# Feed-forward pipeline rework: two leading tiles at the start, a merged last down-projection with borrowed weight space, and an interleaved final normalisation

A Trainium2 kernel in Tile, reviewed for correctness before it was run.

## The reference

~~~python
import jax, jax.numpy as jnp
from jax import lax
import numpy as np
D_MODEL = 1024
BATCH = 1
SEQ = 1024
DEPTH = 1
DEC_BATCH = 1
DEC_SEQ = 64
PAST_LEN = 512
CHUNK = 64
QBLOCK = 128
D_FF = 2816
MLA_HEADS = 8
MLA_Q_LORA = 256
MLA_KV_LORA = 128
MLA_NOPE = 64
MLA_ROPE = 32
MLA_V = 64
SB_HEADS = 8
SB_DIM = 64
MIX_WIDTH = MLA_HEADS * MLA_V + SB_HEADS * SB_DIM
IN_WIDTH = MLA_Q_LORA + MLA_KV_LORA + MLA_ROPE + 3 * SB_HEADS * SB_DIM
MLA_SCALE = (MLA_NOPE + MLA_ROPE) ** -0.5
SB_SCALE = SB_DIM ** -0.5
ROPE_THETA = 10000.0
EPS = 1e-6
kernel_name = 'hybrid_mla_stickbreak_macaron_stream_step'
def rmsnorm(x, g):
    xf = x.astype(jnp.float32)
    y = xf * lax.rsqrt(jnp.mean(xf * xf, axis=-1, keepdims=True) + EPS)
    return (y * g.astype(jnp.float32)).astype(x.dtype)
def swiglu(x, w_gate, w_up, w_down):
    return (jax.nn.silu(x @ w_gate) * (x @ w_up)) @ w_down
def rope(x, pos):
    half = MLA_ROPE // 2
    inv_freq = ROPE_THETA ** (-jnp.arange(half, dtype=jnp.float32) / half)
    ang = pos.astype(jnp.float32)[:, None] * inv_freq[None, :]
    cos = jnp.cos(ang)[None, :, None, :]
    sin = jnp.sin(ang)[None, :, None, :]
    xf = x.astype(jnp.float32)
    x1, x2 = xf[..., :half], xf[..., half:]
    return jnp.concatenate([x1 * cos - x2 * sin, x1 * sin + x2 * cos], axis=-1).astype(x.dtype)
def sweep_query_blocks(fn, q_pos, *qs):
    nq = q_pos.shape[0]
    blk = QBLOCK if nq % QBLOCK == 0 else nq
    nb = nq // blk
    def split(a):
        return jnp.moveaxis(a.reshape(a.shape[0], nb, blk, *a.shape[2:]), 1, 0)
    out = lax.map(lambda a: fn(*a), (q_pos.reshape(nb, blk),) + tuple(split(a) for a in qs))
    out = jnp.moveaxis(out, 0, 1)
    return out.reshape(out.shape[0], nq, *out.shape[3:])
def mla_block(qp, q_lat, q_rope, latent, krope, k_pos):
    s = (jnp.einsum('bqhc,bkc->bhqk', q_lat, latent, preferred_element_type=jnp.float32)
         + jnp.einsum('bqhr,bkr->bhqk', q_rope, krope, preferred_element_type=jnp.float32)) * MLA_SCALE
    visible = (k_pos[None, :] // CHUNK) <= (qp[:, None] // CHUNK)
    s = jnp.where(visible[None, None], s, -jnp.inf)
    p = jax.nn.softmax(s, axis=-1).astype(latent.dtype)
    return jnp.einsum('bhqk,bkc->bqhc', p, latent)
def sb_block(qp, q, k, v, k_pos):
    z = jnp.einsum('bqhd,bkhd->bhqk', q, k, preferred_element_type=jnp.float32) * SB_SCALE
    before = (k_pos[None, :] < qp[:, None])[None, None]
    log_beta = jax.nn.log_sigmoid(z)
    log_rest = jnp.where(before, jax.nn.log_sigmoid(-z), 0.0)
    tail = lax.cumsum(log_rest, axis=3, reverse=True) - log_rest
    a = jnp.where(before, jnp.exp(log_beta + tail), 0.0).astype(v.dtype)
    return jnp.einsum('bhqk,bkhd->bqhd', a, v)
def token_mix(u, pos, past_latent, past_krope, past_k, past_v,
              w_in, g_q, w_uq, g_kv, w_uk, w_uv, g_mla_out, g_sb_out, w_out):
    B, S, _ = u.shape
    sbw = SB_HEADS * SB_DIM
    i1 = MLA_Q_LORA
    i2 = i1 + MLA_KV_LORA
    i3 = i2 + MLA_ROPE
    c_q, c_kv, k_r, q_sb, k_sb, v_sb = jnp.split(u @ w_in, [i1, i2, i3, i3 + sbw, i3 + 2 * sbw], axis=-1)
    q = jnp.einsum('bsc,chd->bshd', rmsnorm(c_q, g_q), w_uq)
    q_rope = rope(q[..., MLA_NOPE:], pos)
    q_lat = jnp.einsum('bshd,chd->bshc', q[..., :MLA_NOPE], w_uk)
    latent_new = rmsnorm(c_kv, g_kv)
    krope_new = rope(k_r[:, :, None, :], pos)[:, :, 0, :]
    q_sb = q_sb.reshape(B, S, SB_HEADS, SB_DIM)
    k_new = k_sb.reshape(B, S, SB_HEADS, SB_DIM)
    v_new = v_sb.reshape(B, S, SB_HEADS, SB_DIM)
    if past_latent is None:
        latent, krope, keys, vals, k_pos = latent_new, krope_new, k_new, v_new, pos
    else:
        n_past = past_latent.shape[1]
        latent = jnp.concatenate([past_latent, latent_new], axis=1)
        krope = jnp.concatenate([past_krope, krope_new], axis=1)
        keys = jnp.concatenate([past_k, k_new], axis=1)
        vals = jnp.concatenate([past_v, v_new], axis=1)
        k_pos = jnp.concatenate([jnp.arange(n_past, dtype=pos.dtype), pos])
    o_lat = sweep_query_blocks(lambda qp, ql, qr: mla_block(qp, ql, qr, latent, krope, k_pos), pos, q_lat, q_rope)
    o_mla = jnp.einsum('bshc,chd->bshd', o_lat, w_uv)
    o_sb = sweep_query_blocks(lambda qp, qq: sb_block(qp, qq, keys, vals, k_pos), pos, q_sb)
    o = jnp.concatenate([rmsnorm(o_mla, g_mla_out).reshape(B, S, MLA_HEADS * MLA_V),
                         rmsnorm(o_sb, g_sb_out).reshape(B, S, SB_HEADS * SB_DIM)], axis=-1)
    return o @ w_out, (latent_new, krope_new, k_new, v_new)
def encoder_layer(x, pos, past_latent, past_krope, past_k, past_v,
                  g_pre_ff1, w_gate1, w_up1, w_down1, g_post_ff1,
                  g_pre_mix, w_in, g_q, w_uq, g_kv, w_uk, w_uv, g_mla_out, g_sb_out, w_out, g_post_mix,
                  g_pre_ff2, w_gate2, w_up2, w_down2, g_post_ff2, g_final):
    h = x + 0.5 * rmsnorm(swiglu(rmsnorm(x, g_pre_ff1), w_gate1, w_up1, w_down1), g_post_ff1)
    m, rows = token_mix(rmsnorm(h, g_pre_mix), pos, past_latent, past_krope, past_k, past_v,
                        w_in, g_q, w_uq, g_kv, w_uk, w_uv, g_mla_out, g_sb_out, w_out)
    h = h + rmsnorm(m, g_post_mix)
    h = h + 0.5 * rmsnorm(swiglu(rmsnorm(h, g_pre_ff2), w_gate2, w_up2, w_down2), g_post_ff2)
    return rmsnorm(h, g_final), rows
def setup_inputs(seed: int = 0) -> dict:
    key = jax.random.key(seed)
    ks = iter(jax.random.split(key, 40))
    L = DEPTH
    def nrm(shape, fan_in):
        return jax.random.normal(next(ks), shape, jnp.float32) * fan_in ** -0.5
    def gain(shape):
        return 1.0 + 0.05 * jax.random.normal(next(ks), shape, jnp.float32)
    def unit(shape):
        return jax.random.normal(next(ks), shape, jnp.float32)
    return {
        'x_prompt': unit((BATCH, SEQ, D_MODEL)),
        'x_sample': unit((DEC_BATCH, DEC_SEQ, D_MODEL)),
        'cache_mla_latent': unit((L, DEC_BATCH, PAST_LEN, MLA_KV_LORA)),
        'cache_mla_krope': unit((L, DEC_BATCH, PAST_LEN, MLA_ROPE)),
        'cache_sb_k': unit((L, DEC_BATCH, PAST_LEN, SB_HEADS, SB_DIM)),
        'cache_sb_v': unit((L, DEC_BATCH, PAST_LEN, SB_HEADS, SB_DIM)),
        'g_pre_ff1': gain((L, D_MODEL)),
        'w_gate1': nrm((L, D_MODEL, D_FF), D_MODEL),
        'w_up1': nrm((L, D_MODEL, D_FF), D_MODEL),
        'w_down1': nrm((L, D_FF, D_MODEL), D_FF),
        'g_post_ff1': gain((L, D_MODEL)),
        'g_pre_mix': gain((L, D_MODEL)),
        'w_in': nrm((L, D_MODEL, IN_WIDTH), D_MODEL),
        'g_q': gain((L, MLA_Q_LORA)),
        'w_uq': nrm((L, MLA_Q_LORA, MLA_HEADS, MLA_NOPE + MLA_ROPE), MLA_Q_LORA),
        'g_kv': gain((L, MLA_KV_LORA)),
        'w_uk': nrm((L, MLA_KV_LORA, MLA_HEADS, MLA_NOPE), MLA_KV_LORA),
        'w_uv': nrm((L, MLA_KV_LORA, MLA_HEADS, MLA_V), MLA_KV_LORA),
        'g_mla_out': gain((L, MLA_HEADS, MLA_V)),
        'g_sb_out': gain((L, SB_HEADS, SB_DIM)),
        'w_out': nrm((L, MIX_WIDTH, D_MODEL), MIX_WIDTH),
        'g_post_mix': gain((L, D_MODEL)),
        'g_pre_ff2': gain((L, D_MODEL)),
        'w_gate2': nrm((L, D_MODEL, D_FF), D_MODEL),
        'w_up2': nrm((L, D_MODEL, D_FF), D_MODEL),
        'w_down2': nrm((L, D_FF, D_MODEL), D_FF),
        'g_post_ff2': gain((L, D_MODEL)),
        'g_final': gain((L, D_MODEL)),
    }
def reference(x_prompt, x_sample, cache_mla_latent, cache_mla_krope, cache_sb_k, cache_sb_v,
              g_pre_ff1, w_gate1, w_up1, w_down1, g_post_ff1,
              g_pre_mix, w_in, g_q, w_uq, g_kv, w_uk, w_uv, g_mla_out, g_sb_out, w_out, g_post_mix,
              g_pre_ff2, w_gate2, w_up2, w_down2, g_post_ff2, g_final):
    weights = (g_pre_ff1, w_gate1, w_up1, w_down1, g_post_ff1,
               g_pre_mix, w_in, g_q, w_uq, g_kv, w_uk, w_uv, g_mla_out, g_sb_out, w_out, g_post_mix,
               g_pre_ff2, w_gate2, w_up2, w_down2, g_post_ff2, g_final)
    pos_p = jnp.arange(x_prompt.shape[1], dtype=jnp.int32)
    pos_s = cache_mla_latent.shape[2] + jnp.arange(x_sample.shape[1], dtype=jnp.int32)
    hp, hs = x_prompt, x_sample
    rows_p, rows_s = [], []
    for l in range(DEPTH):
        wl = [w[l] for w in weights]
        hp, rp = encoder_layer(hp, pos_p, None, None, None, None, *wl)
        hs, rs = encoder_layer(hs, pos_s, cache_mla_latent[l], cache_mla_krope[l],
                               cache_sb_k[l], cache_sb_v[l], *wl)
        rows_p.append(rp)
        rows_s.append(rs)
    def stack(rows, i):
        return jnp.stack([r[i] for r in rows])
    return (hp, hs,
            stack(rows_p, 0), stack(rows_p, 1), stack(rows_p, 2), stack(rows_p, 3),
            stack(rows_s, 0), stack(rows_s, 1), stack(rows_s, 2), stack(rows_s, 3))
_drawn_inputs = setup_inputs
def setup_inputs(seed=0):
    import zlib
    import numpy as np
    out = dict(_drawn_inputs(seed))
    spreads = {}
    factors = {'g_post_ff2': 3.513}
    for name, (base, spread) in spreads.items():
        noise = np.random.default_rng([zlib.crc32(name.encode()), seed]).standard_normal(out[name].shape)
        drawn = base * np.exp(spread * noise) if base else spread * noise
        out[name] = __import__('jax').numpy.asarray(drawn.astype(out[name].dtype))
    for name, factor in factors.items():
        out[name] = (out[name] * factor).astype(out[name].dtype)
    return out
~~~

## The kernel before

This version passed the check below.

Parts that the change does not touch are left out, as marked.

~~~python
from contextlib import ExitStack
import numpy as np
import concourse.bass as bass
import concourse.tile as tile
from concourse import mybir
F32 = mybir.dt.float32
F32R = mybir.dt.float32r
AF = mybir.ActivationFunctionType
ALU = mybir.AluOpType
AX = mybir.AxisListType
PSUM = bass.MemoryType.PSUM
DRAM = bass.MemoryType.DRAM
P = 128
D = 1024
KT = D // P
H = KT // 2
SEQ = 1024
DEC = 64
PAST = 512
NTOK = SEQ + DEC
NKEY = SEQ + PAST + DEC
DFF = 2816
FT = DFF // P
HEADS = 8
HD = 64
EPS = 1e-6
BIG = 1e30
MLA_SCALE = 96 ** -0.5
SB_SCALE = 64 ** -0.5
GAINS = ["pre1", "post1", "premix", "postmix", "pre2", "post2", "final"]
G1 = (0, 576, 288)
G2 = (576, 512, 512)
GROUP = 4
AHEAD = 4.0
RING = 6
SLACK = 1.15
EARLY = 3
EASE = 0.8
LATE = 3.0
CACHED = 1.3
BLOCKED = object()
def f(ap):
    return ap.bitcast(F32)
class Layer:
    def __init__(self, tc, ctx, a):
        self.tc, self.nc, self.a = tc, tc.nc, a
        nc = self.nc
        self.const = ctx.enter_context(tc.tile_pool(name="const", bufs=1))
        nc.scalar.preload_act_table_set("natural_log_exp_and_others")
# ... lines 50 to 53 left out
        self.filler = iter(())
        self.mixed = False
        self.psf = ctx.enter_context(tc.tile_pool(name="psf", bufs=3, space=PSUM))
        self.psa = ctx.enter_context(tc.tile_pool(name="psa", bufs=1, space=PSUM))
        self.dram = ctx.enter_context(tc.tile_pool(name="dram", bufs=1, space=DRAM))
        c = self.const
        def load(name, shape, dt=F32):
            t = c.tile(list(shape), dt, name="c_" + name)
            nc.sync.dma_start(t, a[name])
            return t
        self.ones = c.tile([P, P], F32, name="ones")
        nc.vector.memset(self.ones, 1.0)
        self.eps = c.tile([P, 1], F32, name="eps")
        nc.vector.memset(self.eps, EPS)
        self.one = self.ones[:, 0:1]
        self.load = load
        def scratch(name, shape):
            return self.dram.tile(list(shape), F32, name=name)
        self.h1 = [scratch(f"h1_{g}", [P, KT, T]) for g, (_, T, _) in enumerate((G1, G2))]
        self.h2 = scratch("h2", [P, KT, G1[1]])
        self.o_s = [scratch(f"o_{g}", [D, T]) for g, (_, T, _) in enumerate((G1, G2))]
        self.qm = [scratch(f"qm_{g}", [HEADS, P, T]) for g, (_, T, _) in enumerate((G1, G2))]
        self.qs = [scratch(f"qs_{g}", [512, T]) for g, (_, T, _) in enumerate((G1, G2))]
        self.kn = [scratch(f"kn_{g}", [512, T]) for g, T in enumerate((576, 512, 512))]
        self.kr = [scratch(f"kr_{g}", [32, T]) for g, T in enumerate((576, 512, 512))]
        self.ks = [scratch(f"ks_{g}", [512, T]) for g, T in enumerate((576, 512, 512))]
        self.vm = [scratch(f"vm_{g}", [T, 512]) for g, T in enumerate((576, 512, 512))]
        self.vs = [scratch(f"vs_{g}", [T, 512]) for g, T in enumerate((576, 512, 512))]
    def load_gains(self):
        nc = self.nc
        self.gains = self.load("gains", [P, len(GAINS) * KT])
        for n in ("post1", "post2"):
            i = GAINS.index(n) * KT
            nc.vector.tensor_scalar(self.gains[:, i:i + KT], self.gains[:, i:i + KT], 0.5, None, op0=ALU.mult)
    def late(self):
        nc, a = self.nc, self.a
# ... lines 90 to 94 left out
        nc.sync.dma_start(self.kr[2], a["c_kr"])
        nc.sync.dma_start(self.ks[2], a["c_k"])
        nc.sync.dma_start(self.vs[2], a["c_v"])
    def gain(self, name, kt):
        i = GAINS.index(name) * KT + kt
        return self.gains[:, i:i + 1]
    def split(self, hi, lo, scale=None, x=None):
        nc = self.nc
        if x is None:
            x = f(lo)
        if scale is None:
            nc.scalar.copy(hi, x)
            nc.vector.tensor_tensor(lo, x, f(hi), op=ALU.subtract)
        else:
            nc.scalar.activation(hi, x, AF.Copy, scale=scale)
            nc.vector.scalar_tensor_tensor(lo, x, scale, f(hi), op0=ALU.mult, op1=ALU.subtract)
    def mul(self, out, lhsT, rhs, start, stop):
        n = 1
        for d in out.shape[1:]:
# ... lines 114 to 119 left out
    def turn_over(self, out, x, ident):
        self.clock += 0.11
        self.nc.tensor.transpose(out, x, ident)
    def run(self, steps):
        for _ in steps:
            pass
# ... lines 126 to 130 left out
    def done(self, t):
        self.wait(t - AHEAD)
        return t
    def mm3(self, out, whi, wlo, xhi, xlo, first, last):
        mm = self.mul
        mm(out, lhsT=whi, rhs=xhi, start=first, stop=False)
        mm(out, lhsT=whi, rhs=xlo, start=False, stop=False)
        mm(out, lhsT=wlo, rhs=xhi, start=False, stop=last)
    def steps(self, out, whi, wlo, xhi, xlo, first, last):
        for w, x in ((whi, xhi), (whi, xlo), (wlo, xhi)):
            self.mul(out, lhsT=w, rhs=x, start=first and w is whi and x is xhi, stop=last and w is wlo)
            yield True
    def bank_f(self):
        return self.psf.tile([P, 512], F32, name="f")
    def bank_m(self):
# ... lines 146 to 149 left out
        t = self.psa.tile([P, 2, 512] if self.turn == 3 else [P, 512], F32, name="vtts"[self.turn],
# ... lines 151 to 155 left out
    def evict(self, n):
        self.busy = max(self.busy, self.clock) + SLACK * (n / 960 + 0.15)
        self.free[self.turn] = self.busy + 0.3
    def square(self, tmp, acc, x, first):
        nc = self.nc
        if first:
            nc.scalar.activation(acc, x, AF.Square)
        else:
            sq = tmp()
            nc.scalar.activation(sq, x, AF.Square)
            nc.vector.tensor_tensor(acc, acc, sq, op=ALU.add)
    def rsqrt(self, bank, acc, T, width, r):
        nc = self.nc
        C = T if T <= 512 else T // 2
        for c0 in range(0, T, C):
            ps = bank()
            self.mul(ps[:, :C], lhsT=self.ones, rhs=acc[:, c0:c0 + C], start=True, stop=True)
            nc.scalar.activation(r[:, c0:c0 + C], ps[:, :C], AF.Ln, bias=self.eps, scale=1.0 / width)
            if bank == self.bank_m:
                self.evict(C)
            nc.scalar.activation(r[:, c0:c0 + C], r[:, c0:c0 + C], AF.Exp, scale=-0.5)
    def rms_pe(self, tmp, bank, tiles, T, r):
        nc = self.nc
        ps = bank()[:, :T]
        for k, x in enumerate(tiles):
            sq = tmp()
            nc.scalar.activation(sq, x, AF.Square)
            self.mul(ps, lhsT=self.ones, rhs=sq, start=k == 0, stop=k == len(tiles) - 1)
        nc.scalar.activation(r, ps, AF.Ln, bias=self.eps, scale=1.0 / D)
        nc.scalar.activation(r, r, AF.Exp, scale=-0.5)
    def rms(self, tmp, bank, tiles, T, width, r=None, at=None):
        acc = tmp()
        t = self.clock + 0.5
        for i, x in enumerate(tiles):
            self.square(tmp, acc, x, i == 0)
            t = max(t, at[i] if at else 0.0) + SLACK * (T / 960 + 0.15)
            self.done(t)
        r = acc if r is None else r
        self.wait(t + 1.0)
        self.rsqrt(bank, acc, T, width, r)
        self.at_r = self.clock + 0.4 + 2 * SLACK * (T / 1200 + 0.25)
        return r
    def scaled(self, tmp, src, name, r, hi, lo, ks=range(KT), pace=True):
        t, at = max(self.at_r, self.clock), []
        T = hi.shape[2]
        for k in ks:
            x = tmp()
            self.nc.vector.scalar_tensor_tensor(x, src(k), self.gain(name, k), r, op0=ALU.mult, op1=ALU.mult)
            self.split(hi[:, k, :], lo[:, k, :], x=x)
            t += SLACK * (2 * T / 960 + 0.3)
            at.append(t + 0.5)
            if pace:
                self.done(t)
        return at
    def residual(self, x, y, name, k, r, res):
        nc = self.nc
        if res is not None:
            nc.sync.dma_start(x, res)
        nc.vector.scalar_tensor_tensor(y, y, self.gain(name, k), r, op0=ALU.mult, op1=ALU.mult)
        nc.vector.tensor_tensor(y, y, x, op=ALU.add)
    def weight(self, pool, src):
        there, self.there = self.there, self.clock + 5.0
        lo = pool.tile([P, 1024], F32R, name="wl")
        hi = pool.tile([P, 1024], F32R, name="wh")
        for c in (0, 512):
            raw = pool.tile([P, 512], F32, name="wr")
            self.nc.sync.dma_start(raw, src[:, c:c + 512])
            self.split(hi[:, c:c + 512], lo[:, c:c + 512], x=raw)
        self.wait(there)
        return hi, lo
    def unit(self, pool, src):
        lo = pool.tile([P, 512], F32R, name="wl")
        hi = pool.tile([P, 512], F32R, name="wh")
        raw = pool.tile([P, 512], F32, name="wr")
        self.nc.sync.dma_start(raw, src)
        self.split(hi, lo, x=raw)
        return hi, lo
    def ffn(self, pool, tmp, n, g, xhi, xlo, y, end=None, tail=None):
        nc, a = self.nc, self.a
        _, T, C = g
        wg, wu, wd = a[f"wg{n}"], a[f"wu{n}"], a[f"wd{n}"]
        pend = []
        def units(src):
            return [self.unit(pool, src[:, i:i + 512]) for i in (0, 512)]
        def product(part, ws, first, dt, c0, C):
            ps = self.bank_f()
            ks = slice(dt % H * P, dt % H * P + P)
            for i, ((wh, wl), (_, hh, hl)) in enumerate(zip(ws, part)):
                yield from self.steps(ps[:, :C], wh[:, ks], wl[:, ks], hh[:, c0:c0 + C], hl[:, c0:c0 + C],
                                      i == 0, i == len(part) - 1)
            yy = y[:, dt, c0:c0 + C]
            if first:
                nc.scalar.copy(yy, ps[:, :C])
            else:
                nc.vector.tensor_tensor(yy, ps[:, :C], yy, op=ALU.add)
        def down(part, first):
            for half in range(2):
                ws = [self.unit(pool, wd[mi][:, half * 512:half * 512 + 512]) for mi, _, _ in part]
                for dt in range(half * H, half * H + H):
                    for c0 in range(0, T, C):
                        yield from product(part, ws, first, dt, c0, C)
        def down_last(part, step, beside):
            ws = [[self.unit(pool, wd[mi][:, half * 512:half * 512 + 512]) for mi, _, _ in part] for half in range(2)]
            if step:
                order = [(dt, c0, step) for c0 in range(0, T, step) for dt in range(KT)]
            else:
                order = [(dt, c0, C) for dt in range(KT) for c0 in range(0, T, C)]
            for dt, c0, n in order:
                for _ in product(part, ws[dt // H], False, dt, c0, n):
                    yield True
                next(beside, None)
        for m in range(0, FT, GROUP):
            part = []
            for mi in range(m, min(m + GROUP, FT)):
                if mi == m + 1 and pend:
                    yield from down(pend.pop(0), m == GROUP)
                gw = units(wg[mi])
                uw = units(wu[mi])
                hh = pool.tile([P, T], F32R, name="hh")
                hl = pool.tile([P, T], F32R, name="hl")
                for c0 in range(0, T, C):
                    cs = slice(c0, c0 + C)
                    pg = self.bank_f()
                    pu = self.bank_f()
                    for ps, ws in ((pg, gw), (pu, uw)):
                        for k in range(KT):
                            wh, wl = ws[k // H]
                            ks = slice(k % H * P, k % H * P + P)
                            yield from self.steps(ps[:, :C], wh[:, ks], wl[:, ks], xhi[:, k, cs], xlo[:, k, cs],
                                                  k == 0, k == KT - 1)
                    s = tmp()[:, :C]
                    nc.scalar.activation(s, pg[:, :C], AF.Exp, scale=-1.0)
                    nc.scalar.activation(s, s, AF.Ln, bias=self.one)
                    nc.scalar.activation(s, s, AF.Exp, scale=-1.0)
                    nc.vector.tensor_tensor(s, pg[:, :C], s, op=ALU.mult)
                    nc.vector.tensor_tensor(s, pu[:, :C], s, op=ALU.mult)
                    self.split(hh[:, cs], hl[:, cs], x=s)
                part.append((mi, hh, hl))
            pend.append(part)
        while end and not self.mixed:
            yield BLOCKED
        end = end() if end else iter(())
        yield from down_last(pend.pop(0), tail, end)
        self.run(end)
    def project(self, gi, g, hi, lo, pool, ev, tmp, at):
        nc, a = self.nc, self.a
        t0, T, C = g
        nt = [(i, min(P, T - i)) for i in range(0, T, P)]
        def tok_proj(wh, wl, m, kts, xh, xl, cs, c):
            ps = self.bank_m()
            for k in range(kts):
                self.wait(at[k])
                self.mm3(ps[:m, :c], wh[:, k * m:k * m + m], wl[:, k * m:k * m + m],
                         xh(k, cs), xl(k, cs), k == 0, k == kts - 1)
            return ps
        uh = lambda k, cs: hi[:, k, cs]
        ul = lambda k, cs: lo[:, k, cs]
        cq = [tmp() for m in range(2)]
        cql = ev.tile([P, 2, T], F32R, name="ll")
        cqh = ev.tile([P, 2, T], F32R, name="lh")
        for m in range(2):
            wh, wl = self.weight(pool, a["win"][m])
            for c0 in range(0, T, C):
                cs = slice(c0, c0 + C)
                ps = tok_proj(wh, wl, P, KT, uh, ul, cs, C)
                nc.scalar.copy(cq[m][:, cs], ps[:, :C])
                self.evict(C)
        r = self.rms(tmp, self.bank_m, cq, T, 256)
        for m in range(2):
            nc.vector.scalar_tensor_tensor(cq[m], cq[m], self.small[:, m:m + 1], r, op0=ALU.mult, op1=ALU.mult)
            self.split(cqh[:, m, :], cql[:, m, :], x=cq[m])
        there = self.at_r + SLACK * 2 * (2.2 * T / 960 + 0.4)
        tab = ev.tile([P, T], F32, name="tab")
        nc.sync.dma_start(tab, a["cq"][:, t0:t0 + T])
        wh, wl = self.weight(pool, a["wkr"])
        kro = tmp()[0:32]
        kr2 = tmp()
        for c0 in range(0, T, C):
            cs = slice(c0, c0 + C)
            ps = tok_proj(wh, wl, P, KT, uh, ul, cs, C)
            nc.vector.tensor_tensor(kro[:, cs], ps[64:96, :C], tab[64:96, cs], op=ALU.mult)
            nc.vector.tensor_tensor(kr2[0:32, cs], ps[96:128, :C], tab[96:128, cs], op=ALU.mult)
            self.evict(2 * C)
        nc.vector.tensor_tensor(kro, kro, kr2[0:32], op=ALU.add)
        nc.sync.dma_start(a["o_kr"][:, t0:t0 + T], kro)
        nc.sync.dma_start(self.kr[gi], kro)
        def stick_proj(m):
            wh, wl = self.weight(pool, a["win"][3 + m])
            e = tmp()
            for c0 in range(0, T, C):
                cs = slice(c0, c0 + C)
                ps = tok_proj(wh, wl, P, KT, uh, ul, cs, C)
                nc.any.tensor_copy(e[:, cs], ps[:, :C])
                self.evict(C)
            rows = slice((m % 4) * P, (m % 4) * P + P)
            if m < 4:
                nc.sync.dma_start(self.qs[gi][rows], e)
            else:
                nc.sync.dma_start(self.ks[gi][rows], e)
                nc.sync.dma_start(a["o_k"][rows, t0:t0 + T], e)
        for m in range(4):
            stick_proj(m)
        for m in range(2):
            wh, wl = self.weight(pool, a["wuq"][m])
            self.wait(there)
            for h in range(4):
                e = tmp()
                for c0 in range(0, T, C):
                    cs = slice(c0, c0 + C)
                    ps = self.bank_m()
                    for k in range(2):
                        ws = slice((k * 4 + h) * P, (k * 4 + h) * P + P)
                        self.mm3(ps[:, :C], wh[:, ws], wl[:, ws], cqh[:, k, cs], cql[:, k, cs], k == 0, k == 1)
                    nc.vector.tensor_tensor(e[:, cs], ps[:, :C], tab[:, cs], op=ALU.mult)
                    self.evict(C)
                nc.sync.dma_start(self.qm[gi][4 * m + h], e)
        lal = ev.tile([P, 2, T], F32R, name="ll")[:, 0, :]
        lah = ev.tile([P, 2, T], F32R, name="lh")[:, 0, :]
# ... lines 374 to 407 left out
    def cached(self, pool, ev, tmp):
        nc, a = self.nc, self.a
        wh, wl = self.weight(pool, a["wukv"])
        cal = ev.tile([P, PAST], F32R, name="ll")
        cah = ev.tile([P, PAST], F32R, name="lh")
# ... lines 413 to 416 left out
        self.latent_kv(ev, tmp, wh, wl, cah, cal, PAST, PAST, 2)
    def latent_kv(self, ev, tmp, wh, wl, lah, lal, T, C, si):
        nc = self.nc
        for m in range(4):
# ... lines 421 to 444 left out
    def load_keys(self, pool, kind, h, parts):
        nc = self.nc
        lo = pool.tile([P, self.keys], F32R, name="kl", bufs=self.ahead)
        hi = pool.tile([P, self.keys], F32R, name="kh", bufs=self.ahead)
# ... lines 449 to 463 left out
    def load_values(self, pool, pair, parts):
        nc = self.nc
        v = pool.tile([P, -(-self.keys // P), 2, 2, HD], F32R, name="v")
# ... lines 467 to 484 left out
    def scores(self, ops, n):
        nh = 1 if n <= 512 else 2
        w = max(n // nh, 256)
        if nh == 2 or not self.odd:
            self.bank_s = self.psa.tile([P, 2, 512], F32, name="s")
# ... lines 490 to 496 left out
    def stick(self, pool, ps, nh, w, n, mask):
        nc = self.nc
        a = pool.tile([P, self.keys], F32, name="a", bufs=RING - (self.keys > 576))
# ... lines 500 to 502 left out
        if flat:
            zs = pool.tile([P, self.keys], F32, name="z", bufs=1)
# ... lines 505 to 526 left out
    def soft(self, pool, ps, nh, w, n, mask, total):
        nc = self.nc
        a = pool.tile([P, self.keys], F32, name="a", bufs=RING - (self.keys > 576))
# ... lines 530 to 532 left out
        mx = pool.tile([P, 1], F32, name="mx")
# ... lines 534 to 550 left out
    def weighted(self, pool, ab, v, h, tiles, o, par, then):
        nc = self.nc
        yield self.free[0]
        pv = self.psa.tile([P, 512], F32, name="v")
        def turned(j):
            tr = self.psa.tile([P, 4, P], F32, name="t", bufs=2)
            ph = pool.tile([P, 4, P], F32R, name="ph")
            pl = pool.tile([P, 4, P], F32R, name="pl")
# ... lines 559 to 569 left out
            return self.took(2.4), j, ph, pl, order
        def product(j, ph, pl, order):
            for s, jj in enumerate(order):
                for p in (pl, ph):
# ... lines 574 to 586 left out
        half = pool.tile([64, 256], F32, name="half")
# ... lines 588 to 593 left out
    def headnorm(self, pool, o, n, row, gi, c0, sums=None, total=None):
# ... lines 595 to 597 left out
        if total is not None:
            yield from self.turn_bank()
            e = self.sum_rows(pool, total.rearrange("p b h -> p (b h)"), 4)
            turned = self.psa.tile([P, 4, P], F32, name="t", bufs=2)
# ... lines 602 to 605 left out
        sq = pool.tile([P, 512], F32, name="osq")
# ... lines 607 to 611 left out
        ps = self.psa.tile([P, 512], F32, name="t", bufs=2)
# ... lines 613 to 626 left out
    def attend(self, pool, gi):
# ... lines 628 to 633 left out
        while True:
# ... lines 635 to 649 left out
            else:
                self.wait(min(t[0] for t in tasks))
    def products(self):
        while True:
# ... lines 654 to 663 left out
    def blocks(self, pool, gi):
# ... lines 665 to 670 left out
        for i, (pair, kind, what, par) in enumerate(heads):
            ops, v = made.pop(0)
            if par == 0:
                o = pool.tile([P, 512], F32, name="o")
                total = pool.tile([P, 4, 2], F32, name="total") if kind == "mla" else None
# ... lines 676 to 680 left out
            else:
                yield from self.prompt_head(pool, kind, pair, par, gi, 4 * gi, ops, vv, o, total)
    def load_head(self, pool, gi, pair, kind, what, par):
        mla = kind == "mla"
        v = None
# ... lines 686 to 693 left out
    def prompt_ops(self, pool, mla, h, gi):
# ... lines 695 to 700 left out
        ql = pool.tile([P, 512], F32R, name="ql", bufs=self.ahead)
        qh = pool.tile([P, 512], F32R, name="qh", bufs=self.ahead)
# ... lines 703 to 712 left out
        return kh, kl, qh, ql
    def prompt_head(self, pool, kind, pair, par, gi, b0, ops, v, o, total):
        nc = self.nc
        mla = kind == "mla"
# ... lines 717 to 748 left out
    def sum_rows(self, pool, total, nb):
        nc = self.nc
        n = total.shape[1]
        se = pool.tile([P, 8], F32, name="se")
        nc.vector.scalar_tensor_tensor(se[:, :n], total, EPS, total, op0=ALU.mult, op1=ALU.mult)
        e = pool.tile([P, 4, 2, HD], F32, name="e4")
# ... lines 755 to 757 left out
    def sample_ops(self, pool, mla, h, par):
# ... lines 759 to 764 left out
        ql = pool.tile([P, 512], F32R, name="ql", bufs=self.ahead)
        qh = pool.tile([P, 512], F32R, name="qh", bufs=self.ahead)
# ... lines 767 to 781 left out
    def sample_pair(self, pool, kind, pair, ops, v):
# ... lines 783 to 787 left out
        if mla:
            total = pool.tile([P, 1], F32, name="total1")
# ... lines 790 to 802 left out
    def sample_products(self, pool, mla, pair, t, v, total):
        nc = self.nc
        aT = pool.tile([P, 5, P], F32, name="aT")
        yield from self.turn_bank()
        tr = self.psa.tile([P, 4, P], F32, name="t", bufs=2)
# ... lines 808 to 812 left out
        tr = self.psa.tile([P, 4, P], F32, name="t", bufs=2)
# ... lines 814 to 817 left out
        pv = self.psa.tile([P, 512], F32, name="v")
        o = pool.tile([P, 64], F32, name="o1")
        half = pool.tile([64, 256], F32, name="half")
# ... lines 821 to 831 left out
        if mla:
            se = pool.tile([P, 1], F32, name="se1")
            nc.vector.scalar_tensor_tensor(se, total, EPS, total, op0=ALU.mult, op1=ALU.mult)
            e = pool.tile([P, P], F32, name="e1")
            nc.vector.tensor_scalar(e, self.blk, se, float(HD), op0=ALU.mult, op1=ALU.mult)
            sums = [(e, self.ident[:, 0:64], 0, 64), (e, self.ident[:, 64:128], 0, 64)]
        self.norms.append((self.clock + 1.4, self.headnorm(pool, o, 64, pair + (0 if mla else 4), 0, 512, sums)))
    def mix_out(self, pool, tmp, acc, bank, gi, g, hi, lo, y, r2):
        nc, a = self.nc, self.a
        t0, T, C = g
# ... lines 842 to 851 left out
        for m in range(KT):
            wh, wl = ws.pop(0) if ws else self.weight(pool, a["wout"][m])
            for c0 in range(0, T, C):
                cs = slice(c0, c0 + C)
                ps = self.bank_m()
                for i, k in enumerate(order):
                    self.wait(there - (6.0 if i < KT - 2 else 0.0))
                    ks = slice(k * P, k * P + P)
                    self.mm3(ps[:, :C], wh[:, ks], wl[:, ks], hi[:, k, cs], lo[:, k, cs], i == 0, i == KT - 1)
                nc.any.tensor_copy(y[:, m, cs], ps[:, :C])
                self.evict(2 * C)
            self.square(tmp, s1, y[:, m], m == 0)
        self.wait(self.clock + SLACK * (3 * T / 1000 + 1.0))
        self.rsqrt(bank, s1, T, D, s1)
        t = self.clock + 0.4 + 2 * SLACK * (T / 1200 + 0.25)
        for k in range(KT):
            self.residual(tmp(), y[:, k], "postmix", k, s1, self.h1[gi][:, k])
            if gi == 0:
                nc.sync.dma_start(self.h2[:, k], y[:, k])
            self.square(tmp, r2, y[:, k], k == 0)
            t = self.done(t + SLACK * (2.7 * T / 960 + 0.4))
        self.wait(t + 2.0)
        self.rsqrt(bank, r2, T, D, r2)
        self.at_r = self.clock + 0.4 + 2 * SLACK * (T / 1200 + 0.25)
def body(tc, a, ctx):
    nc = tc.nc
    L = Layer(tc, ctx, a)
    groups = (G1, G2)
    xT = a["xT"]
    TM = 576
    fp = ctx.enter_context(tc.tile_pool(name="ffn", bufs=1))
    sizes = {"wr": 4, "wl": 8, "wh": 8, "hh": GROUP + 1, "hl": GROUP + 1}
    class Stream:
        def tile(self, shape, dt, name):
            return fp.tile(shape, dt, name=name, bufs=sizes.get(name, 1))
    F = Stream()
    def ftmp(T):
        return lambda: fp.tile([P, TM], F32, name="tmp", bufs=3)[:, :T]
    def fact():
        return fp.tile([P, 512], F32, name="act", bufs=3)
    def pair(pool, T, name):
        return pool.tile([P, KT, T], F32R, name=name + "h"), pool.tile([P, KT, T], F32R, name=name + "l")
    def streamed(tmp, src):
        def get(k):
            x = tmp()
            nc.sync.dma_start(x, src[:, k])
            return x
        return get
    def ytile(T):
        return fp.tile([P, KT, T], F32, name="y")
    def finish(gi, y, n, bank):
        t0, T, C = groups[gi]
        tmp = ftmp(T)
        post, res = ("post1", xT[gi]) if n == 1 else ("post2", L.h2)
        r = L.rms(tmp, bank, [y[:, k] for k in range(KT)], T, D)
        t, at = L.at_r, []
        for k in range(KT):
            L.residual(tmp(), y[:, k], post, k, r, res[:, k])
            if n == 1:
                nc.sync.dma_start(L.h1[gi][:, k], y[:, k])
            t = L.done(t + SLACK * (2.2 * T / 960 + 0.3))
            at.append(t)
        if n == 1:
            return at
        r = L.rms(tmp, bank, [y[:, k] for k in range(KT)], T, D, at=at)
        t = L.at_r
        for k in range(KT):
            o = tmp()
            nc.vector.scalar_tensor_tensor(o, y[:, k], L.gain("final", k), r, op0=ALU.mult, op1=ALU.mult)
            nc.sync.dma_start(a["yT"][k * P:k * P + P, t0:t0 + T], o)
            t = L.done(t + SLACK * (T / 960 + 0.15))
    def last(gi, y, res, pool, step):
        t0, T, C = groups[gi]
        yT = a["yT"].rearrange("(k p) t -> p k t", p=P)
        for c0 in range(0, T, step):
            cs = slice(c0, c0 + step)
            tmp = lambda: pool.tile([P, step], F32, name="t", bufs=4)
            def norm():
                r = pool.tile([P, step], F32, name="r", bufs=4)
                if c0 + step == T:
                    L.rms_pe(tmp, L.bank_f, [y[:, k, cs] for k in range(KT)], step, r)
                else:
                    for k in range(KT):
                        L.square(tmp, r, y[:, k, cs], k == 0)
                    L.rsqrt(L.bank_f, r, step, D, r)
                return r
            r = norm()
            for k in range(KT):
                L.residual(res[:, k, cs], y[:, k, cs], "post2", k, r, None)
            r = norm()
            for k in range(0, KT, 2):
                o = pool.tile([P, 2, step], F32, name="out", bufs=2)
                for i in range(2):
                    nc.vector.scalar_tensor_tensor(o[:, i], y[:, k + i, cs], L.gain("final", k + i), r,
                                                   op0=ALU.mult, op1=ALU.mult)
                nc.sync.dma_start(yT[:, k:k + 2, t0 + c0:t0 + c0 + step], o)
    def premix(tmp, bank, y, T, hi, lo, at):
        r = L.rms(tmp, bank, [y[:, k, :] for k in range(KT)], T, D, at=at)
        return L.scaled(tmp, lambda k: y[:, k, :], "premix", r, hi, lo)
    def work(pool, T, n=4):
        L.there = L.clock + 6.0
        class W:
            def tile(self, shape, dt, name):
                return pool.tile(shape, dt, name=name, bufs=2)
        return lambda: pool.tile([P, T], F32, name="e", bufs=n), W(), lambda: pool.tile([P, T], F32, name="acc")
    T1, T2 = G1[1], G2[1]
    x1 = pair(fp, T2, "x")
    with tc.tile_pool(name="x0", bufs=1) as xp:
        x0 = pair(xp, T1, "x")
        y = ytile(T1)
        half = T1 // 2
        y0 = ytile(T1)
        zero = L.ffn(F, fact, 1, G1, *x0, y0)
        for c0 in (0, half):
            cs = slice(c0, c0 + half)
            for k in range(0, KT, 2):
                nc.sync.dma_start(y[:, k:k + 2, cs], xT[0][:, k:k + 2, cs])
            if c0 == 0:
                L.load_gains()
            tmp = lambda: xp.tile([P, half], F32, name="t", bufs=5)
            r = xp.tile([P, half], F32, name="r", bufs=2)
            L.rms_pe(tmp, L.bank_f, [y[:, k, cs] for k in range(KT)], half, r)
            L.at_r = 0.0
            L.scaled(tmp, lambda k: y[:, k, cs], "pre1", r, x0[0][:, :, cs], x0[1][:, :, cs], pace=False)
            if c0 == 0:
                for _ in range(EARLY):
                    next(zero)
        L.filler = zero
        L.wait(L.clock + 60.0)
        L.late()
        tmp = lambda: xp.tile([P, T2], F32, name="p", bufs=4)
        get = streamed(tmp, xT[1])
        r = L.rms(tmp, L.bank_f, (get(k) for k in range(KT)), T2, D)
        L.scaled(tmp, get, "pre1", r, *x1)
        L.run(zero)
    rx = fp.tile([P, TM], F32, name="rx")[:, :T1]
    y1 = ytile(T2)
    x2, h2 = [], []
    opened = ExitStack()
    def prep2():
        x2.extend(pair(fp, T1, "x"))
        L.at_r = 0.0
        for k in range(KT):
            L.scaled(ftmp(T1), lambda k: h2[0][:, k], "pre2", rx, *x2, ks=[k], pace=False)
            yield True
        opened.close()
    first = L.ffn(F, fact, 1, G2, *x1, y1, end=prep2)
    L.filler = first
    at = finish(0, y0, 1, L.bank_m)
    with tc.tile_pool(name="m0", bufs=1) as mp:
        tmp, wp, acc = work(mp, T1)
        L.cached(wp, mp, tmp)
        u = pair(mp, T1, "u")
        at = premix(tmp, L.bank_m, y0, T1, *u, at)
        L.project(0, G1, *u, wp, mp, tmp, at)
    with tc.tile_pool(name="a0", bufs=2) as ap:
        L.attend(ap, 0)
    mp = opened.enter_context(tc.tile_pool(name="o0", bufs=1))
    tmp, wp, acc = work(mp, T1, 3)
    o = pair(mp, T1, "o")
    h2.append(mp.tile([P, KT, T1], F32, name="y"))
    L.mix_out(wp, tmp, acc, L.bank_m, 0, G1, *o, h2[0], rx)
    L.mixed = True
    L.run(first)
    y2 = ytile(T1)
    second = L.ffn(F, fact, 2, G1, *x2, y2)
    L.filler = second
    rz = fp.tile([P, TM], F32, name="rx")[:, :T2]
    at = finish(1, y1, 1, L.bank_m)
    with tc.tile_pool(name="m1", bufs=1) as mp:
        tmp, wp, acc = work(mp, T2)
        u = pair(mp, T2, "u")
        at = premix(tmp, L.bank_m, y1, T2, *u, at)
        L.project(1, G2, *u, wp, mp, tmp, at)
    with tc.tile_pool(name="a1", bufs=2) as ap:
        L.attend(ap, 1)
    hp = ctx.enter_context(tc.tile_pool(name="h", bufs=1))
    h = hp.tile([P, KT, T2], F32, name="h")
    with tc.tile_pool(name="m2", bufs=1) as mp:
        tmp, wp, acc = work(mp, T2)
        o = pair(mp, T2, "o")
        L.mix_out(wp, tmp, acc, L.bank_m, 1, G2, *o, h, rz)
    lp = ctx.enter_context(tc.tile_pool(name="last", bufs=1))
    x3 = pair(lp, T2, "x")
    tmp = lambda: lp.tile([P, T2], F32, name="e", bufs=3)
    L.wait(L.at_r)
    for k in range(KT):
        L.at_r = 0.0
        L.scaled(tmp, lambda k: h[:, k], "pre2", rz, *x3, ks=[k], pace=False)
        L.wait(L.clock + LATE)
    L.run(second)
    y3 = lp.tile([P, KT, T2], F32, name="y")
    third = L.ffn(F, fact, 2, G2, *x3, y3, tail=T2 // 2)
    L.filler = third
    finish(0, y2, 2, L.bank_m)
    L.run(third)
    last(1, y3, h, lp, T2 // 2)
OUTS = {"yT": (D, NTOK), "o_lat": (P, NTOK), "o_kr": (32, NTOK), "o_k": (512, NTOK), "o_v": (NTOK, 512)}
def layout(inp):
    A = {k: np.asarray(v) for k, v in inp.items()}
    c = np.ascontiguousarray
    d = {}
    x = np.concatenate([A["x_prompt"][0], A["x_sample"][0]], 0).T.reshape(KT, P, NTOK)
    d["xT0"] = c(np.concatenate([x[:, :, :512], x[:, :, SEQ:]], 2).transpose(1, 0, 2))
    d["xT1"] = c(x[:, :, 512:SEQ].transpose(1, 0, 2))
    gn = ["g_pre_ff1", "g_post_ff1", "g_pre_mix", "g_post_mix", "g_pre_ff2", "g_post_ff2", "g_final"]
    d["gains"] = c(np.concatenate([A[n][0].reshape(KT, P).T for n in gn], 1))
    sm = np.zeros((P, 8), np.float32)
    sm[:, 0:2] = A["g_q"][0].reshape(2, P).T
# ... lines 1061 to 1066 left out
    for n in (1, 2):
        d[f"wg{n}"] = tiles(A[f"w_gate{n}"][0])
        d[f"wu{n}"] = tiles(A[f"w_up{n}"][0])
        d[f"wd{n}"] = c(A[f"w_down{n}"][0].reshape(FT, P, D))
    wi = A["w_in"][0]
    d["win"] = tiles(np.concatenate([wi[:, :384], wi[:, 416:1440]], 1))
# ... lines 1073 to 1086 left out
    inv = np.float32(10000.0) ** (-np.arange(16, dtype=np.float32) / np.float32(16))
    ang = (pos[:, None] * inv[None, :]).astype(np.float32)
    cos, sin = np.cos(ang).T, np.sin(ang).T
    ck = np.concatenate([cos, cos, -sin, sin], 0).astype(np.float32)
    d["cq"] = c(np.concatenate([np.ones((64, NTOK)), ck], 0)).astype(np.float32)
    d["ident"] = np.eye(P, dtype=np.float32)
    b = np.zeros((P, P), np.float32)
    b[:64, :64] = b[64:, 64:] = 1.0 / 64
    d["blk"] = b
    i = np.arange(P)
    d["tri"] = np.where(i[None, :] < i[:, None], 0.0, -BIG).astype(np.float32)
    return d
def build(nc, arrays):
    a = {k: nc.dram_tensor("in_" + k, v.shape, mybir.dt.from_np(v.dtype), kind="ExternalInput").ap()
         for k, v in arrays.items()}
    for k, s in OUTS.items():
        a[k] = nc.dram_tensor("out_" + k, list(s), F32, kind="ExternalOutput").ap()
# ... lines 1104 to 1107 left out
def kernel(**inputs):
    import concourse.bacc as bacc
    from concourse.bass_utils import run_bass_kernel_spmd
    arrays = layout(inputs)
    nc = bacc.Bacc("TRN2", target_bir_lowering=False, num_devices=1, dynamic_dma_scratch_size=1024)
    build(nc, arrays)
    r = run_bass_kernel_spmd(nc, [{"in_" + k: v for k, v in arrays.items()}], core_ids=[0]).results[0]
    y, lat, kr, k, v = (np.asarray(r["out_" + n]) for n in ("yT", "o_lat", "o_kr", "o_k", "o_v"))
    y, lat, kr, k = y.T, lat.T, kr.T, k.T
    c = np.ascontiguousarray
    def both(z, shape):
        p = np.concatenate([z[:512], z[576:]], 0)
        return p.reshape((1, 1, SEQ) + shape), c(z[512:576]).reshape((1, 1, DEC) + shape)
# ... lines 1121 to 1124 left out
~~~

## The change

The change fills PE idle time at both ends of the kernel. At the start, `lead=LEAD` runs two gate/up tiles on the first 288 tokens while the second half of the input is still being normalised. At the end, the last two groups are folded into one six-tile down-projection in 256-token halves. Its twelve weight units fit because the dead `x` pair is lent as nine more slots. `last` becomes a generator stepped after each product, so most of the first half's residual and norms run under the second half's matmuls.

~~~diff
--- before.py
+++ after.py
@@ -33,9 +33,9 @@
 GROUP = 4
 AHEAD = 4.0
 RING = 6
 SLACK = 1.15
-EARLY = 3
+LEAD = 2
 EASE = 0.8
 LATE = 3.0
 CACHED = 1.3
 BLOCKED = object()
@@ -229,13 +229,22 @@
         raw = pool.tile([P, 512], F32, name="wr")
         self.nc.sync.dma_start(raw, src)
         self.split(hi, lo, x=raw)
         return hi, lo
-    def ffn(self, pool, tmp, n, g, xhi, xlo, y, end=None, tail=None):
+    def ffn(self, pool, tmp, n, g, xhi, xlo, y, end=None, tail=None, spare=None, own=None, lead=0):
         nc, a = self.nc, self.a
         _, T, C = g
+        room = []
         wg, wu, wd = a[f"wg{n}"], a[f"wu{n}"], a[f"wd{n}"]
         pend = []
+        def unit(src):
+            if not room:
+                return self.unit(pool, src)
+            hi, lo = room.pop(0)
+            raw = pool.tile([P, 512], F32, name="wr")
+            nc.sync.dma_start(raw, src)
+            self.split(hi, lo, x=raw)
+            return hi, lo
         def units(src):
             return [self.unit(pool, src[:, i:i + 512]) for i in (0, 512)]
         def product(part, ws, first, dt, c0, C):
             ps = self.bank_f()
@@ -254,49 +263,65 @@
                 for dt in range(half * H, half * H + H):
                     for c0 in range(0, T, C):
                         yield from product(part, ws, first, dt, c0, C)
         def down_last(part, step, beside):
-            ws = [[self.unit(pool, wd[mi][:, half * 512:half * 512 + 512]) for mi, _, _ in part] for half in range(2)]
-            if step:
-                order = [(dt, c0, step) for c0 in range(0, T, step) for dt in range(KT)]
-            else:
-                order = [(dt, c0, C) for dt in range(KT) for c0 in range(0, T, C)]
-            for dt, c0, n in order:
-                for _ in product(part, ws[dt // H], False, dt, c0, n):
+            ws = [[unit(wd[mi][:, half * 512:half * 512 + 512]) for mi, _, _ in part] for half in range(2)]
+            order = [(dt, c0) for c0 in range(0, T, step) for dt in range(KT)] if step else \
+                [(dt, c0) for dt in range(KT) for c0 in range(0, T, C)]
+            for dt, c0 in order:
+                for _ in product(part, ws[dt // H], False, dt, c0, step or C):
                     yield True
                 next(beside, None)
+        def open_tile(mi):
+            gw = units(wg[mi])
+            uw = units(wu[mi])
+            room = own if own and mi == FT - 1 else pool
+            hh = room.tile([P, T], F32R, name="hh")
+            hl = room.tile([P, T], F32R, name="hl")
+            return mi, gw, uw, hh, hl
+        def inner(mi, gw, uw, hh, hl, c0):
+            cs = slice(c0, c0 + C)
+            pg = self.bank_f()
+            pu = self.bank_f()
+            for ps, ws in ((pg, gw), (pu, uw)):
+                for k in range(KT):
+                    wh, wl = ws[k // H]
+                    ks = slice(k % H * P, k % H * P + P)
+                    yield from self.steps(ps[:, :C], wh[:, ks], wl[:, ks], xhi[:, k, cs], xlo[:, k, cs],
+                                          k == 0, k == KT - 1)
+            s = tmp()[:, :C]
+            nc.scalar.activation(s, pg[:, :C], AF.Exp, scale=-1.0)
+            nc.scalar.activation(s, s, AF.Ln, bias=self.one)
+            nc.scalar.activation(s, s, AF.Exp, scale=-1.0)
+            nc.vector.tensor_tensor(s, pg[:, :C], s, op=ALU.mult)
+            nc.vector.tensor_tensor(s, pu[:, :C], s, op=ALU.mult)
+            self.split(hh[:, cs], hl[:, cs], x=s)
+        part = []
+        ahead = []
+        for c0 in range(0, T, C) if lead else ():
+            for mi in range(lead):
+                if c0 == 0:
+                    ahead.append(open_tile(mi))
+                yield from inner(*ahead[mi], c0)
+        part.extend((t[0], t[3], t[4]) for t in ahead)
         for m in range(0, FT, GROUP):
+            for mi in range(m, min(m + GROUP, FT)):
+                if mi == m + 1 and pend and not (tail and m + GROUP >= FT):
+                    yield from down(pend.pop(0), m == GROUP)
+                if mi < lead:
+                    continue
+                t = open_tile(mi)
+                for c0 in range(0, T, C):
+                    yield from inner(*t, c0)
+                part.append((mi, t[3], t[4]))
+            pend.append(part)
             part = []
-            for mi in range(m, min(m + GROUP, FT)):
-                if mi == m + 1 and pend:
-                    yield from down(pend.pop(0), m == GROUP)
-                gw = units(wg[mi])
-                uw = units(wu[mi])
-                hh = pool.tile([P, T], F32R, name="hh")
-                hl = pool.tile([P, T], F32R, name="hl")
-                for c0 in range(0, T, C):
-                    cs = slice(c0, c0 + C)
-                    pg = self.bank_f()
-                    pu = self.bank_f()
-                    for ps, ws in ((pg, gw), (pu, uw)):
-                        for k in range(KT):
-                            wh, wl = ws[k // H]
-                            ks = slice(k % H * P, k % H * P + P)
-                            yield from self.steps(ps[:, :C], wh[:, ks], wl[:, ks], xhi[:, k, cs], xlo[:, k, cs],
-                                                  k == 0, k == KT - 1)
-                    s = tmp()[:, :C]
-                    nc.scalar.activation(s, pg[:, :C], AF.Exp, scale=-1.0)
-                    nc.scalar.activation(s, s, AF.Ln, bias=self.one)
-                    nc.scalar.activation(s, s, AF.Exp, scale=-1.0)
-                    nc.vector.tensor_tensor(s, pg[:, :C], s, op=ALU.mult)
-                    nc.vector.tensor_tensor(s, pu[:, :C], s, op=ALU.mult)
-                    self.split(hh[:, cs], hl[:, cs], x=s)
-                part.append((mi, hh, hl))
-            pend.append(part)
         while end and not self.mixed:
             yield BLOCKED
         end = end() if end else iter(())
-        yield from down_last(pend.pop(0), tail, end)
+        if spare:
+            room.extend(spare())
+        yield from down_last(sum(pend, []), tail, end)
         self.run(end)
     def project(self, gi, g, hi, lo, pool, ev, tmp, at):
         nc, a = self.nc, self.a
         t0, T, C = g
@@ -919,33 +944,58 @@
             o = tmp()
             nc.vector.scalar_tensor_tensor(o, y[:, k], L.gain("final", k), r, op0=ALU.mult, op1=ALU.mult)
             nc.sync.dma_start(a["yT"][k * P:k * P + P, t0:t0 + T], o)
             t = L.done(t + SLACK * (T / 960 + 0.15))
-    def last(gi, y, res, pool, step):
+    def last(gi, y, res, pool):
         t0, T, C = groups[gi]
+        step = T // 2
         yT = a["yT"].rearrange("(k p) t -> p k t", p=P)
-        for c0 in range(0, T, step):
-            cs = slice(c0, c0 + step)
-            tmp = lambda: pool.tile([P, step], F32, name="t", bufs=4)
-            def norm():
-                r = pool.tile([P, step], F32, name="r", bufs=4)
-                if c0 + step == T:
-                    L.rms_pe(tmp, L.bank_f, [y[:, k, cs] for k in range(KT)], step, r)
-                else:
-                    for k in range(KT):
-                        L.square(tmp, r, y[:, k, cs], k == 0)
-                    L.rsqrt(L.bank_f, r, step, D, r)
-                return r
-            r = norm()
-            for k in range(KT):
-                L.residual(res[:, k, cs], y[:, k, cs], "post2", k, r, None)
-            r = norm()
-            for k in range(0, KT, 2):
-                o = pool.tile([P, 2, step], F32, name="out", bufs=2)
-                for i in range(2):
-                    nc.vector.scalar_tensor_tensor(o[:, i], y[:, k + i, cs], L.gain("final", k + i), r,
-                                                   op0=ALU.mult, op1=ALU.mult)
-                nc.sync.dma_start(yT[:, k:k + 2, t0 + c0:t0 + c0 + step], o)
+        tmp = lambda: pool.tile([P, step], F32, name="t", bufs=4)
+        row = lambda: pool.tile([P, step], F32, name="r", bufs=4)
+        def scale(ps, r):
+            nc.scalar.activation(r, ps, AF.Ln, bias=L.eps, scale=1.0 / D)
+            nc.scalar.activation(r, r, AF.Exp, scale=-0.5)
+        def moved(k, cs, r):
+            L.residual(res[:, k, cs], y[:, k, cs], "post2", k, r, None)
+        def out(k, cs, r):
+            o = pool.tile([P, 2, step], F32, name="e", bufs=5)
+            for i in range(2):
+                nc.vector.scalar_tensor_tensor(o[:, i], y[:, k + i, cs], L.gain("final", k + i), r,
+                                               op0=ALU.mult, op1=ALU.mult)
+            nc.sync.dma_start(yT[:, k:k + 2, t0 + cs.start:t0 + cs.stop], o)
+        one, two = slice(0, step), slice(step, T)
+        r1, r2, r3, r4 = row(), row(), row(), row()
+        for k in range(KT):
+            L.square(tmp, r1, y[:, k, one], k == 0)
+            yield
+        ps = None
+        for k in range(KT):
+            if k < KT - 1:
+                L.square(tmp, r3, y[:, k, two], k == 0)
+            if k == 0:
+                L.rsqrt(L.bank_f, r1, step, D, r1)
+            elif k < 5:
+                for i in range(2 * k - 2, 2 * k):
+                    moved(i, one, r1)
+                    L.square(tmp, r2, y[:, i, one], i == 0)
+            elif k == 6:
+                L.rsqrt(L.bank_f, r2, step, D, r2)
+            if k < KT - 1:
+                yield
+        sq = tmp()
+        nc.scalar.activation(sq, y[:, KT - 1, two], AF.Square)
+        ps = L.bank_f()[:, :step]
+        L.mul(ps, lhsT=L.ones, rhs=r3, start=True, stop=False)
+        L.mul(ps, lhsT=L.ones, rhs=sq, start=False, stop=True)
+        scale(ps, r3)
+        for k in range(0, KT, 2):
+            out(k, one, r2)
+        for k in range(KT):
+            moved(k, two, r3)
+        L.rms_pe(tmp, L.bank_f, [y[:, k, two] for k in range(KT)], step, r4)
+        for k in range(0, KT, 2):
+            out(k, two, r4)
+        yield
     def premix(tmp, bank, y, T, hi, lo, at):
         r = L.rms(tmp, bank, [y[:, k, :] for k in range(KT)], T, D, at=at)
         return L.scaled(tmp, lambda k: y[:, k, :], "premix", r, hi, lo)
     def work(pool, T, n=4):
@@ -960,22 +1010,32 @@
         x0 = pair(xp, T1, "x")
         y = ytile(T1)
         half = T1 // 2
         y0 = ytile(T1)
-        zero = L.ffn(F, fact, 1, G1, *x0, y0)
+        zero = L.ffn(F, fact, 1, G1, *x0, y0, lead=LEAD)
         for c0 in (0, half):
             cs = slice(c0, c0 + half)
             for k in range(0, KT, 2):
                 nc.sync.dma_start(y[:, k:k + 2, cs], xT[0][:, k:k + 2, cs])
             if c0 == 0:
                 L.load_gains()
             tmp = lambda: xp.tile([P, half], F32, name="t", bufs=5)
             r = xp.tile([P, half], F32, name="r", bufs=2)
+            L.at_r = 0.0
+            if c0 == 0:
+                for k in range(KT):
+                    L.square(tmp, r, y[:, k, cs], k == 0)
+                L.rsqrt(L.bank_f, r, half, D, r)
+                L.scaled(tmp, lambda k: y[:, k, cs], "pre1", r, x0[0][:, :, cs], x0[1][:, :, cs], pace=False)
+                for _ in range(3 * KT):
+                    next(zero)
+                continue
             L.rms_pe(tmp, L.bank_f, [y[:, k, cs] for k in range(KT)], half, r)
-            L.at_r = 0.0
-            L.scaled(tmp, lambda k: y[:, k, cs], "pre1", r, x0[0][:, :, cs], x0[1][:, :, cs], pace=False)
-            if c0 == 0:
-                for _ in range(EARLY):
+            for _ in range(3 * KT):
+                next(zero)
+            for k in range(KT):
+                L.scaled(tmp, lambda k: y[:, k, cs], "pre1", r, x0[0][:, :, cs], x0[1][:, :, cs], ks=[k], pace=False)
+                for _ in range((LEAD - 1) * 6 if k < KT - 1 else 0):
                     next(zero)
         L.filler = zero
         L.wait(L.clock + 60.0)
         L.late()
@@ -1032,21 +1092,23 @@
         o = pair(mp, T2, "o")
         L.mix_out(wp, tmp, acc, L.bank_m, 1, G2, *o, h, rz)
     lp = ctx.enter_context(tc.tile_pool(name="last", bufs=1))
     x3 = pair(lp, T2, "x")
-    tmp = lambda: lp.tile([P, T2], F32, name="e", bufs=3)
+    tmp = lambda: lp.tile([P, T2], F32, name="e", bufs=5)
     L.wait(L.at_r)
     for k in range(KT):
         L.at_r = 0.0
         L.scaled(tmp, lambda k: h[:, k], "pre2", rz, *x3, ks=[k], pace=False)
         L.wait(L.clock + LATE)
     L.run(second)
     y3 = lp.tile([P, KT, T2], F32, name="y")
-    third = L.ffn(F, fact, 2, G2, *x3, y3, tail=T2 // 2)
+    def spare():
+        both = [z.rearrange("p k t -> p (k t)") for z in pair(fp, T1, "x")]
+        return [[z[:, i:i + 512] for z in both] for i in range(0, KT * T1, 512)]
+    third = L.ffn(F, fact, 2, G2, *x3, y3, end=lambda: last(1, y3, h, lp), tail=T2 // 2, spare=spare, own=lp)
     L.filler = third
     finish(0, y2, 2, L.bank_m)
     L.run(third)
-    last(1, y3, h, lp, T2 // 2)
 OUTS = {"yT": (D, NTOK), "o_lat": (P, NTOK), "o_kr": (32, NTOK), "o_k": (512, NTOK), "o_v": (NTOK, 512)}
 def layout(inp):
     A = {k: np.asarray(v) for k, v in inp.items()}
     c = np.ascontiguousarray
~~~

## The check

The check is the build for the chip, then a run in the instruction-level simulator with its race detector on. The run must end, and the outputs must be finite and agree with the reference within bounds. The ways it can end:

A. it passes
B. a data race: two accesses to the same memory (SBUF, PSUM or DRAM) that nothing orders, a PSUM bank conflict among them
C. a semaphore race: a wait that different increments can meet, or an increment or clear that is not ordered with a wait and can change what the wait sees
D. deadlock or hang: instructions wait on each other for ever, whether the build finds the cycle, the simulator stops, or the run times out
E. NaN or inf turns up in an output or on the way
F. wrong values: finite, but they differ from the reference by more than the check allows
G. a read of memory that was never written or still holds another tile's data, or an access out of bounds
H. the build refuses the kernel: no space, an operand or instruction that the hardware rules do not allow, or a check of the builder such as low-precision accumulation
I. the chip stops the program with an error

## The review, before the run

**Leading tiles against `x0`.** The generator may not read tokens 288–575 before `scaled` writes them. One `inner` call is 2·8·3 = 48 steps. Before the second half of `x0` is complete, the code takes 24 + 24 + 7·6 = 90 steps, because the last `k` takes 0. The first `c0=288` step is number 97, since `c0` is the outer loop over two tiles. Safe by 6 steps.

**Weight slots at the start.** Each `open_tile` holds four `wl`/`wh` pairs, and two tiles hold eight, exactly `sizes`. `open_tile(2)` follows both tiles' second pass in program order, so slots come free.

**`hh`/`hl`, five slots.** At the start, tiles 0–4 are live when `down` runs at `mi == 5`. With `lead`, group 0 is 0, 1 from `part.extend`, then 2, 3, in order. `first` is still `m == GROUP`, so `y` is copied before it is added to.

In the tail, 12–15 are released at `mi == 17`. Tiles 16–20 then fill five slots, and 21 comes from `own`. Without that, the sixth tile would have no slot.

**Merged down-projection.** The guard `m + GROUP >= FT` first holds at m=20, so `sum(pend, [])` is 16–21 for the tail call and 20–21 for the others. Twelve units are needed. `range(0, KT * T1, 512)` over 4608 gives nine slices with no remainder, and three come from the pool's eight. The `room` in `open_tile` is local and does not shadow the list used by `unit`.

**The borrowed `x` pair.** It shares the one-slot tags `xh`/`xl` with `x2`. `L.run(second)` emits every read of `x2` before `third` exists, so the slot can be released. Slices are disjoint, and each is fully written by `split` before a matmul reads it. `rearrange` on a tile is already used for `total`.

**The generator `last`.** `down_last` makes 16 products and 16 `next` calls. The first eight squares each follow the product that finishes that `dt`. The second loop yields seven times, and call 16 runs through to the final `yield`. Column 7 of half two is read only after its product.

`r3` holds columns 0–6, and the second matmul adds column 7. `moved` on half one starts after `r1` is complete and touches columns disjoint from the running products. `r2` is complete at k=4 and used from k=6.

**Re-entry.** A `wait` inside `last` would resume a running generator. The methods it calls (`square`, `rsqrt` with `bank_f`, `residual`, `rms_pe`) contain no visible `wait`, and `mul` was already called inside the filler.

**PSUM.** `bank_f` has three slots. The worst case is `pg`, `pu` and a norm bank. Each accumulation group has its own bank, so no `first_mm` clears another group's bits, the hazard on the Trainium skill's PSUM page.

**The `y` slot.** `y0` shares one slot with the input tile, but its first write is in `down` at `mi == 5`, after all input reads. Later pacing is relative to `clock`, so the order of `y1` against `y0` should not change.

**Other slots.** `r` has four tiles in four slots. `t` tiles are short-lived. `e` uses five slots of 2 KiB for both shapes.

**Numerics.** The three-product split is unchanged, and the six-tile sum stays in fp32 PSUM.

**Least trusted: SBUF space in `lp`.** The `ffn` pool is about 134,656 bytes per partition and `h` is 16,384. `lp` grows from 67,584 to 71,680: +4096 for `e`, +4096 for `hh`/`hl`, −4096 for `out`. With about 2.3 KB of constants the total is about 225,060 bytes.

The Trainium skill's SBUF page gives 224 KiB active, less the descriptor scratch. With `dynamic_dma_scratch_size=1024` taken as bytes per partition, that leaves 228,352. It fits by about 3 KB, although some constants are in omitted lines. The old `o0` phase already needed about 222,000.

Chances: A 82%, B 2%, C 1%, D 4%, E 1%, F 2%, G 2%, H 5%, I 1%.

Forecast: A

## The result

The version passed the check. It also gave the right result on a Trainium2 chip.

## Why

No run with a part left out is shown. The explanation rests on counts in the code, on the pass, and on the right result on the chip. Every slip below is not run.

**Leading tiles against `x0`.** One `inner` call yields 2·8·3 = 48 steps. Before the second half of `x0` is complete, the code draws 24, then 24, then 7·6 from `range((LEAD - 1) * 6 if k < KT - 1 else 0)`, which is 90. With `c0` as the outer loop, steps 1 to 96 read only tokens 0 to 287, so no matmul is traced before the `scaled` that writes its operand. With the loops exchanged, steps 49 to 54 would follow the `scaled` of `k=0` alone. Steps 52 to 54 would then read column `k=1` of the second half, not yet written at that point in the code.

**Weight slots at the start.** Each `open_tile` takes four units, so two lead tiles fill the eight slots of `wl` and `wh`. A `LEAD` of 3 would put the third tile's units, traced in the `c0 == 0` pass, in wait for slots of tile 0. Tile 0's last reads come later in code, in its second pass. The `f` banks are first written in code order, so that pass could not overtake.

**PSUM at the start.** The first writes of tag `f` are the `rsqrt` bank, `pg`, the `rms_pe` bank, then `pu`. Three slots suffice, since `pu` can take the first one once the `Ln` has read it.

**Six tiles in the last down-projection.** `down` frees tiles 12 to 15 at `mi == 17`, so 16 to 20 hold the five `hh`/`hl` slots. `room = own if own and mi == FT - 1 else pool` gives tile 21 its own pair. From the pool, tile 21's write, traced first, would wait for tile 16. Tile 16 is last read in the merged products, which come later and also need tile 21.

**Twelve weight units.** `range(0, KT * T1, 512)` over 4608 gives nine slices; three units come from the pool. Without `spare`, the ninth unit would wait for the first, whose last reader is the second half's fourth product. The first half's fifth to eighth products come before that reader and need units nine to twelve.

**The lent `x` pair.** `L.run(second)` traces every read of `x2` before `third` exists, so the one slot of `xh` and `xl` can pass on. Nine slices of 512 cover all 4608 columns, and `split` writes each before a matmul reads it.

**The stepped `last`.** `down_last` makes 16 `next` calls, each after its product. Calls 1 to 8 square the column just finished. Calls 9 to 15 square columns 0 to 6 of half two, and `moved` touches half one only. Call 16 alone reads column 7 of half two. If the square of half two took column `k + 1` at trip `k`, it would use values before the last addition, and the norm would be finite but wrong.

**Space.** The ffn pool (134,656 bytes), `h` (16,384) and `lp` (71,680) make 222,720 bytes per partition before constants. The build accepted it.

**Not settled.** The exact space margin depends on left-out constants. The pacing inside `wait` is left out too, so the order of `y1` against `y0` is shown only by the passing run. No timing is shown.

## On a chip

The Trainium skill, "ScalarE: Activation LUTs", says table results are not exact to fp32, so whether the `Exp` and `Ln` results keep the outputs within bounds is a question for each set of inputs. The right result on the chip closes this for the inputs that were run and says nothing about others.

## The review in hindsight

The forecast of A was right. The deciding steps were counts. "Before the second half of `x0` is complete, the code takes 24 + 24 + 7·6 = 90 steps" against a first second-half read at 97 closed the start. "Tiles 16–20 then fill five slots, and 21 comes from `own`" and the nine slices plus three pool units closed the two slot deadlocks the merged down-projection invites. Matching 16 `next` calls to 16 products closed the stepped `last`.

Two lines were thinner. "Later pacing is relative to `clock`, so the order of `y1` against `y0` should not change" names no code line. It can be firmed up in part: `first` has `lead` 0 and no `tail`, so its order of steps is unchanged, and `L.run(zero)` drains the lead generator first. "The worst case is `pg`, `pu` and a norm bank" is the right number, but four first writes fall on three slots at the start. The review did not say that the `rsqrt` bank is free again before `pu` needs it.

Space was fairly named as least trusted, with sums that hold for the pools shown; the constants are partly in left-out lines.

## What to carry to other kernels

When a generator is stepped by hand against code that fills its input, count its yields up to the first read of each region and compare that with the steps drawn before the write. When groups are merged, count every tile that stays live until the merged reader against the slots of its tag. When a dead buffer is lent out, check that its last reader comes earlier in code and that the borrower writes every byte it reads.
